# A change to a kernel

A Trainium2 kernel in raw Bass. Each change is traced through the code before it is run; then its result is given, and at the end why.

## The inputs

From the reference program:

~~~python
D_MODEL = 1024
BATCH = 1
SEQ = 1024
DEPTH = 1
DEC_BATCH = 8
DEC_SEQ = 1
PAST_LEN = 8192
PAGE_SIZE = 128
MIX_WIDTH = D_MODEL
HEAD_DIM = 64
RWKV_WIDTH = MIX_WIDTH // 2
RWKV_HEADS = RWKV_WIDTH // HEAD_DIM
RWKV_DECAY_LORA = 64
RWKV_A_LORA = 64
RWKV_GATE_LORA = 128
RWKV_GN_EPS = 64e-5
SWA_WIDTH = MIX_WIDTH - RWKV_WIDTH
SWA_HEADS = SWA_WIDTH // HEAD_DIM
SWA_KV_HEADS = 2
SWA_GROUP = SWA_HEADS // SWA_KV_HEADS
WINDOW = 128
ROPE_THETA = 10000.0
ATTN_SCALE = HEAD_DIM ** -0.5
D_FF = 2816
CONV_WIDTH = 3
NORM_EPS = 1e-6
MASK_VALUE = -1e30
RWKV_SIZES = (RWKV_WIDTH, RWKV_WIDTH, RWKV_WIDTH, RWKV_DECAY_LORA, RWKV_A_LORA, RWKV_GATE_LORA)
RWKV_COLS = sum(RWKV_SIZES)
SWA_SIZES = (SWA_WIDTH, SWA_KV_HEADS * HEAD_DIM, SWA_KV_HEADS * HEAD_DIM)
PROJ_COLS = RWKV_COLS + sum(SWA_SIZES)
kernel_name = 'hymba_rwkv7_swa_sink_convffn_step'
~~~

The reference program's inputs, by name, type and shape:

~~~text
x_prompt: float32 [1, 1024, 1024]
x_sample: float32 [8, 1, 1024]
state_rwkv_wkv: float32 [1, 8, 8, 64, 64]
state_rwkv_shift: float32 [1, 8, 1792]
cache_swa_k: float32 [1, 8, 128, 2, 64]
cache_swa_v: float32 [1, 8, 128, 2, 64]
state_ffn_conv: float32 [1, 8, 2, 5632]
c_prompt: float32 [1, 1024]
c_sample: float32 [8, 1024]
w_ada: float32 [1, 1024, 6144]
b_ada: float32 [1, 6144]
norm_pre_mix: float32 [1, 1024]
norm_post_mix: float32 [1, 1024]
norm_pre_ffn: float32 [1, 1024]
norm_post_ffn: float32 [1, 1024]
w_in: float32 [1, 1024, 2560]
rwkv_mu: float32 [1, 1792]
rwkv_w0: float32 [1, 512]
rwkv_w_up: float32 [1, 64, 512]
rwkv_a0: float32 [1, 512]
rwkv_a_up: float32 [1, 64, 512]
rwkv_g_up: float32 [1, 128, 512]
rwkv_k_k: float32 [1, 512]
rwkv_k_a: float32 [1, 512]
rwkv_r_k: float32 [1, 8, 64]
rwkv_ln_w: float32 [1, 512]
rwkv_ln_b: float32 [1, 512]
swa_sinks: float32 [1, 8]
w_out: float32 [1, 1024, 1024]
ffn_w_up: float32 [1, 1024, 5632]
ffn_conv_w: float32 [1, 3, 5632]
ffn_conv_b: float32 [1, 5632]
ffn_w_down: float32 [1, 2816, 1024]
~~~

## The kernel

This version passes the check below. Parts that the changes do not touch are left out, as marked.

~~~python
from contextlib import ExitStack
import numpy as np
import concourse.bass as bass
from concourse import mybir
F32 = mybir.dt.float32
F32R = mybir.dt.float32r
U32 = mybir.dt.uint32
BF16 = mybir.dt.bfloat16
ALU = mybir.AluOpType
ACT = mybir.ActivationFunctionType
AX = mybir.AxisListType
P = 128
D = 1024
KD = D // P
T = 1024
NS = 8
N = T + NS
SL = N // 3
# ... lines 19 to 25 left out
HALF, FULL = KD // 2, KD - 2
PAIRS = FC // 2
CW = 3
C = 64
# ... lines 30 to 39 left out
BLK = 16
# ... lines 41 to 46 left out
PARAMS = [("b_ada", 48), ("norm_pre_mix", 8), ("norm_post_mix", 8), ("norm_pre_ffn", 8),
# ... lines 48 to 57 left out
PARAM_AT, PARAM_N = columns(PARAMS)
def build_program(nc, io):
    ctx = ExitStack()
    with ctx:
# ... lines 62 to 75 left out
        (cst, low16, par, mod, cT, cTs, shift_st, tail_shift), LORA_AT = place([
            ("cst", [P, CONST_N], F32), ("low16", [P, BLK, BLK], U32), ("par", [P, PARAM_N], F32),
            ("mod", [P, 48, 9], F32), ("cT", [P, KD, 9], F32), ("cTs", [P, KD, 32], F32),
            ("shift_st", [P, RC, NS], F32), ("tail_shift", [P, RC, NS + 1], F32)], 0)
        (lora, g_up, gs1, gs2, gate, eps, sc_mod), at = place([
            ("lora", [P, RW], F32), ("g_up", [P, RW], F32),
            ("gs1", [P, KD, 9], F32), ("gs2", [P, KD, 9], F32), ("gate", [P, 2, KD, 9], F32),
            ("eps", [P, 6], F32),
            ("sc_mod", [P, 4], F32)], LORA_AT)
        PT0 = (at + 63) // 64 * 64
        (PT,), REM = place([("PT", [P, PC, PW], F32)], PT0)
        (xT,), _ = place([("xT", [P, KD, N], F32)], PT0 + 12 * PW * 4)
        (XS,), RING = place([("XS", [P, KD, 2, N], F32R)], REM)
        (raw, spl), TMP = place([("raw", [P, 4, D], F32), ("spl", [P, 2, 2, D], F32R)], RING)
        (spl_third,), _ = place([("spl_third", [P, 2, D], F32R)], PT0 + 4 * 4 * PW)
        (rs,), _ = place([("rs", [P, N], F32)], TMP)
# ... lines 92 to 186 left out
        ps = ctx.enter_context(nc.psum_tensor("ps", [P, 8, 512], F32))
# ... lines 188 to 192 left out
        def params(name):
            return par[:, PARAM_AT[name][0]:PARAM_AT[name][1]]
# ... lines 195 to 202 left out
        def one(ap, index):
            return ap[bass.ds(index, 1)].rearrange("o p n -> (o p) n")
        sqA = [PT[:, 0, 0:N], PT[:, 1, 0:N]]
        sqA_sum = PT[:, 2, 0:N]
        ones, ident, bones = const("ones"), const("ident"), const("headsum")
# ... lines 208 to 211 left out
        dve_step, act_step = sem("dve_step"), sem("act_step")
        consts_in, small_out = sem("consts_in"), sem("small_out")
        x_in = [sem(f"x_in{i}") for i in range(4)]
        raw_in = [sem(f"raw_in{i}") for i in range(4)]
        zeros_set, silu_c, ada_used, mod_ready = sem("zeros_set"), sem("silu_c"), sem("ada_used"), sem("mod_ready")
        sq_ready, sumsq_ready, std_ready = sem("sq_ready"), sem("sumsq_ready"), sem("std_ready")
        sq_used = sem("sq_used")
        h_ready, h_hi, h_lo = sem("h_ready"), sem("h_hi"), sem("h_lo")
        w_hi, w_lo = sem("w_hi"), sem("w_lo")
        proj_ready, proj_out = sem("proj_ready"), sem("proj_out")
        S = {}
# ... lines 223 to 239 left out
        QUARTERS = ("p1a", "p2a", "Q", "EO", "AR")
# ... lines 241 to 288 left out
        SIGNALS = {
# ... lines 290 to 292 left out
            "unit_act": {"values": ["v_tokens"], "low": ["diag_out"], "p1b": ["bt_out"], "p0": ["at_out"], "p2b": ["kt_out"],
                         "W1": ["w1_out"], "spread": ["d_ready", "dt_ready"], "X": ["x_out"], "Q": ["q_out"],
                         "EO": ["e_out", "o_part"]},
            "unit_dve": {"low": ["md_out", "low_out"], "nbt": ["nbt_out"], "mnk": ["mkt_out", "nkt_out"],
# ... lines 297 to 310 left out
                        COUNTS.setdefault(name, []).append(total)
                        HOME[name] = group
        def signal(name):
            return s(HOME[name])
        def nth(name, count):
            return s(HOME[name]), COUNTS[name][count - 1]
        def s(name):
            if name not in S:
                S[name] = sem(name)
# ... lines 320 to 325 stand in the diff
        LANDED = [(t, k) for h in range(2) for t in range(2) for k in range(HALF * h, HALF * h + HALF)] + TAIL[2 * KD:]
        BANKS = (2, 3, 4, 5, 6, 7, 0, 1)
        def out_thirds(t, n=KD - 1):
            return 2 * t + n - FULL + 1
        def of_third(t, k):
            return KD * t + k + 1
        SUMMED = (KD - 1, KD - 1, KD - 3)
        ADDED, added = {}, 0
        for t, k in LANDED:
# ... lines 335 to 350 left out
        WEIGHTS = ("B1", "T12", "B2", "T34")
# ... lines 352 to 371 left out
        def raw7(n, x):
            slot = 2 * (n % 2) + x
            return raw3[:, slot] if slot < 3 else raw_last[:]
        RAW_USED = [(ADA_A + ADA_B + PC) // 4 + len(range(2 + (slot + 2) % 4, KD, 4)) for slot in range(4)]
        def raw7_in(n, x):
            slot = 2 * (n % 2) + x
            return raw_in[slot], 16 * (RAW_USED[slot] + n // 2)
# ... lines 379 to 389 left out
        def _(sp):
            def dma(dst, src, signal):
                return nc.sync.dma_start(dst, src).then_inc(signal, 16)
            dma(cT[:], io["cT"], s("c_in"))
            for n in range(4):
                dma(raw[:, n], io["ada"][n], raw_in[n])
            dma(cst[:], io["consts"], consts_in)
            dma(par[:], io["params"], consts_in)
            for i in range(4):
                dma(xT[:, 2 * i:2 * i + 2], io["xT"][:, 2 * i:2 * i + 2], x_in[i])
# ... lines 400 to 418 stand in the diff
                    load(io["ada"][ADA_A + n + 4 - PC], n % 4, w_lo, n + 1)
                if ORDER[n] in ROTATED:
                    sp.wait_ge(proj_out, n + 1)
                    if rotations:
                        sp.wait_ge(s("rotated"), rotations)
                    rotations += 1
                    x = PT[:, ORDER[n], PO:PW]
                    for q in range(4):
                        dma(dif[32 * q:32 * q + 32, 1], x[32 * (q ^ 1):32 * (q ^ 1) + 32], s("swapped"))
            sp.wait_ge(s("shifted"), RC)
            dma(io["o_shift"], tail_shift[:], small_out)
            dma(io["o_ks"][:, 0:P - 1, :], io["cache_k"][:, 1:P, :], s("cache_out"))
            dma(io["o_vs"][:, 0:P - 1, :], io["cache_v"][:, 1:P, :], s("cache_out"))
            sp.wait_ge(s("kvrow_ready"), 1)
            dma(io["o_ks"][:, P - 1, :], kvrow[:, 0, :], s("cache_out"))
            dma(io["o_vs"][:, P - 1, :], kvrow[:, 1, :], s("cache_out"))
            dma(io["o_kvp"], PT[:, 18:20, PW - NS - P:PW - NS], s("kvp_out"))
            sp.wait_ge(s("cache_out"), 64)
            dma(Kf[:], io["o_ks"].rearrange("b s d -> s b d"), s("cache_in"))
            dma(Vf[:], io["o_vs"].rearrange("b s d -> s b d"), s("cache_in"))
            with sp.Fori(0, (ADA_B - 4) // 4) as i:
                for j in range(4):
                    load(one(io["ada"], i * 4 + (ADA_A + 4 + j)), j, ada_used, i * 4 + (ADA_A + 1 + j))
            def state(j):
# ... lines 443 to 445 left out
                dma(io["o_wkvp"][:, j], ST[:, NCH - 1], s("states_out"))
# ... lines 447 to 454 left out
            dma(sWKV, io["wkv"].rearrange("p (v k) -> p v k", k=HD), s("wkv_in"))
# ... lines 456 to 460 left out
            for n in range(2):
                dma(out_raw[:, n], io["w_out"][n], s("first_out"))
            sp.wait_ge(s("sample_o"), 1)
            dma(io["o_wkvs"], sWKV, s("wkvs_out"))
# ... lines 465 to 471 left out
            for n in range(2, KD):
                if n >= 6:
                    sp.wait_ge(w_lo, PC + n - 3)
# ... lines 475 to 477 left out
            sp.wait_ge(s("sample_norm"), SAMPLE_AT["low"])
            dma(X2[:], io["xT"], s("x2_in"))
            sp.wait_ge(w_lo, PC + KD)
            def tile(src, slot, count):
                if count is not None:
                    sp.wait_ge(s("w3_lo"), count)
                dma(raw3[:, slot], src, s(f"raw3_in{slot}"))
            for m, c in enumerate((0, FC, 1, FC + 1)):
                if m == 3:
                    for t in range(3):
                        sp.wait_ge(s("x1_low"), t + 1)
                        sp.wait_ge(s("x1_high"), HALF * (t + 1))
# ... lines 490 to 509 left out
            def load_down(q):
# ... lines 511 to 516 left out
                tiles = io["down"][2 * p:2 * p + 2].rearrange("f p c -> p f c")
                if g < 2:
                    dma(w[:, :, 0:HALF * P], tiles[:, :, HALF * P * g:HALF * P * g + HALF * P], down_in(q)[0])
                else:
                    dma(w[:], tiles, down_in(q)[0])
# ... lines 522 to 535 left out
            for q in range(3 * PAIRS):
# ... lines 537 to 539 left out
                elif q == 4:
                    sp.wait_ge(s("conv_done"), 2 * FC)
                    dma(io["o_tail"], ftail[:], small_out)
                    dma(io["o_prev"], conv_st[:, 1], small_out)
# ... lines 544 to 547 left out
                    dma(X1[q - 5], x1_dram[:, :, THIRDS[q - 5]], s("x1_in"))
            for n, (t, k) in enumerate(TAIL):
                if sums_on_pool(t, k):
                    sp.wait_ge(s("y_summed"), sums_before(t, k, True) + 1)
                else:
                    sp.wait_ge(s("y_ready"), sums_before(t, k, False) + 1)
                dma(io["o_y"][:, k, THIRDS[t]], acc[:, k, THIRDS[t]], s("y_out"))
            sp.wait_ge(s("y_out"), 16 * len(TAIL))
            sp.wait_ge(small_out, 16 * 3)
# ... lines 557 to 568 stand in the diff
                pe.wait_ge(s("ada_row"), g + 1)
                for i in range(4):
                    mm = nc.tensor.matmul(ps[:, bank, at + i * 9:at + i * 9 + 9], ada_row[:, i * P:(i + 1) * P],
                                          const("pick9"), start=True, stop=True)
                mm.then_inc(s("ada_turned"), 1)
            def product(bank_set, w, x, x_ready=None, order=range(KD)):
                for k in order:
                    if x_ready is not None:
                        pe.wait_ge(*x_ready(k))
                    for n, (a, b) in enumerate(((0, 0), (0, 1), (1, 0))):
                        for t in range(3):
                            mm = nc.tensor.matmul(ps[:, 3 * bank_set + t, 0:SL], w[:, a, k * P:(k + 1) * P],
                                                  x[:, k, b, t * SL:(t + 1) * SL],
# ... lines 582 to 607 stand in the diff
                        pe.wait_ge(w_lo, n + 1)
# ... lines 609 to 614 stand in the diff
                product(n % 2, split_of(n), XS[:]).then_inc(proj_ready, 1)
            pe.wait_ge(s("late_in"), 16 * 4)
            pe.wait_ge(s("rotated"), 5)
            for n in range(2):
                for i in range(4):
                    mm = nc.tensor.transpose(ps[:, 6 + n, i * P:(i + 1) * P],
                                             PT[:, 19, PO + (4 * n + i) * P:PO + (4 * n + i + 1) * P], ident)
                mm.then_inc(s("v_turns"), 1)
            pe.wait_ge(proj_out, PC)
            def scores(i):
# ... lines 625 to 627 left out
                for j in range(4):
                    for kv in range(2):
                        h = slice(HD * kv, HD * kv + HD)
# ... lines 631 to 668 left out
            def piece_of(piece, j, x):
                half = x // 2 if piece in QUARTERS else x
                first = x % 2 == 0 or piece not in QUARTERS
                par, n = j % 2, half_count(j, half)
# ... lines 673 to 959 left out
            def out_rows(n, rows):
                bank_set = n % 2
                for k in rows:
                    if n == 0:
                        if k == 0:
                            pe.wait_ge(s("sample_norm"), SAMPLE_AT["low"])
# ... lines 966 to 974 left out
            pe.wait_ge(w_lo, PC + 1)
# ... lines 976 to 982 left out
            pe.wait_ge(w_lo, PC + 2)
# ... lines 984 to 987 left out
            for n in range(2, FULL):
                pe.wait_ge(w_lo, PC + n + 1)
                pe.wait_ge(s("out_out"), n - 1)
                product(n % 2, spl[:, n % 2], XS[:]).then_inc(s("out_ready"), 1)
# ... lines 992 to 1023 left out
            for t in range(3):
                for n in range(FULL, KD):
                    if t == 0:
                        pe.wait_ge(w_lo, PC + n + 1)
# ... lines 1028 to 1038 left out
            for m in range(2, 4):
                pe.wait_ge(s("w3_lo"), m + 1)
                pe.wait_ge(s("up_out"), m - 1)
                product(m % 2, spl3[:, m % 3], XS[:]).then_inc(s("ffn_mm"), 1)
# ... lines 1043 to 1062 left out
            def up_pair(n):
                first = n == 2
# ... lines 1065 to 1106 left out
            def down(q):
# ... lines 1108 to 1110 left out
                for x in range(KD):
                    if p == 0:
                        bank_free(g, x)
                    for f in range(2):
                        for term, (a, b) in enumerate(TERMS):
                            if g < 2:
                                t, at = x // HALF, (HALF * f + x % HALF) * P
# ... lines 1118 to 1132 left out
        def _(act):
            mark = [0]
            def link(ins):
                mark[0] += 1
                ins.then_inc(act_step, 1)
                act.wait_ge(act_step, mark[0])
            def inverse_root(dst, src, bias, scale):
                link(nc.scalar.activation(dst, src, ACT.Ln, bias=bias, scale=scale))
# ... lines 1141 to 1143 left out
            nc.scalar.activation(cTs[:, :, 0:9], cT[:], ACT.Silu).then_inc(silu_c, 1)
            nc.scalar.preload_act_table_set(LOG_EXP)
            def ada_out(g, bank):
                act.wait_ge(ada_used, 4 * (g + 1))
                if g >= 1:
                    act.wait_ge(s("ada_turned"), g)
                nc.scalar.activation(ada_row[:], ps[:, bank, :], ACT.Copy).then_inc(s("ada_row"), 1)
            for k in range(KD):
                if k >= 2:
                    act.wait_ge(sq_used, k - 1)
                if k % 2 == 0:
                    act.wait_ge(x_in[k // 2], 16)
                nc.scalar.activation(sqA[k % 2], xT[:, k], ACT.Square).then_inc(sq_ready, 1)
            act.wait_ge(zeros_set, 1)
# ... lines 1158 to 1173 stand in the diff
            act.wait_ge(raw_in[2], (ADA_A // 4 + 1) * 16)
            nc.scalar.activation(spl_third[:, 0], raw[:, 2], ACT.Copy).then_inc(w_hi, 1)
            for n in range(PC):
                if 1 <= n < PC - 2:
                    act.wait_ge(proj_ready, n + 1)
                    act.wait_ge(raw_in[(n + 2) % 4], ((ADA_A + n + 2) // 4 + 1) * 16)
                    whi(n % 2, (n + 2) % 4)
                evac(n)
                if n == 10:
# ... lines 1183 to 1189 left out
            for n in range(2):
                act.wait_ge(s("v_turns"), n + 1)
                nc.scalar.activation(VA[:, 4 * n:4 * n + 4, :], ps[:, 6 + n, :].rearrange("p (i c) -> p i c", c=P),
                                     ACT.Copy).then_inc(s("v_turned"), 1)
            act.wait_ge(s("kvrow_turned"), 1)
            nc.scalar.activation(kvrow[:], ps[0:NS, 6, 0:2 * P].rearrange("p (i c) -> p i c", c=P),
                                 ACT.Copy).then_inc(s("kvrow_ready"), 1)
            def exps(u):
# ... lines 1198 to 1200 left out
                for j in range(4):
                    nc.scalar.activation(S4[:, u % 4, j, lo:], S4[:, u % 4, j, lo:], ACT.Exp, bias=nm[:, u % 4, j:j + 1],
                                         accum_out=den[:, u % 4, j:j + 1])
                nc.scalar.activation(sk[:, u % 4, :], sk[:, u % 4, :], ACT.Exp).then_inc(s("exped"), 1)
            def move(u):
# ... lines 1206 to 1209 left out
                kt = slice(1, 2) if i == 0 else slice(0, 2)
                nc.scalar.activation(PR[:, u % 2, :, kt, :],
                                     ps[:, 4:6, :].rearrange("p b (j k c) -> p (b j) k c", k=2, c=P)[:, :, kt, :],
                                     ACT.Copy).then_inc(s("probs_turned"), 1)
            def mixed_out(i):
                act.wait_ge(s("valued"), i + 1)
                nc.scalar.activation(PT[:, 14:18, PO + i * P:PO + (i + 1) * P],
                                     ps[:, 6, :].rearrange("p (j c) -> p j c", c=P),
                                     ACT.Copy).then_inc(s("mixed"), 1)
            def piece_of(piece, j, x):
                half = x // 2 if piece in QUARTERS else x
                par, n = j % 2, half_count(j, half)
# ... lines 1222 to 1257 left out
                elif piece == "floor":
                    if x != 2:
                        act.wait_ge(*nth("p_norm", j + 1))
                        nc.scalar.activation(slices(F3), ps[:, 4:7, 0:SL], ACT.Relu, bias=eps[:, 3:4]).then_inc(signal("k_floor"), 1)
# ... lines 1262 to 1264 left out
                    nc.scalar.activation(F3, F3, ACT.Ln, bias=eps[:, 2:3], scale=1.0).then_inc(signal("k_log"), 1)
# ... lines 1266 to 1281 left out
                elif piece == "values":
# ... lines 1283 to 1285 left out
                    nc.scalar.activation(vTm.rearrange("p (e z u) c -> p z e (u c)", e=2, z=2),
                                         ps[:, 4:6, :].rearrange("p z (e x) -> p z e x", e=2), ACT.Copy).then_inc(signal("v_tokens"), 1)
                elif piece == "turn_sample":
                    act.wait_ge(s("smp_turns"), 1)
                    nc.scalar.activation(SM48, ps[0:48, 6, :], ACT.Copy).then_inc(s("sm48_ready"), 1)
# ... lines 1291 to 1294 left out
                elif piece == "p1b":
                    act.wait_ge(*nth("p0_mm", n))
                    nc.scalar.activation(by_parity(bT[par][:, u]), narrow(half, 0), ACT.Copy).then_inc(signal("bt_out"), 1)
                elif piece == "p0":
                    act.wait_ge(*nth("p0_mm", n))
                    nc.scalar.activation(by_parity(VI[:, 0, u]), narrow(half, 1), ACT.Copy).then_inc(signal("at_out"), 1)
# ... lines 1301 to 1314 left out
                elif piece == "X":
                    act.wait_ge(*nth("X_mm", n))
                    nc.scalar.activation(by_parity(MP[:, u]), narrow(half, 0), ACT.Copy).then_inc(signal("x_out"), 1)
# ... lines 1318 to 1321 left out
                elif piece == "EO":
# ... lines 1323 to 1326 left out
                    nc.scalar.activation(ET[:, u], out[:, :, par], ACT.Copy).then_inc(signal("e_out"), 1)
                    o = PT[:, 8 + j, PO + half * 512:PO + half * 512 + 512].rearrange("p (u z c) -> p z u c", z=2, c=C)
                    nc.scalar.activation(o, by_parity(out[:, :, 1 - par]), ACT.Copy).then_inc(signal("o_part"), 1)
            FIRST = {1: [("decay", 1)], 2: [("rate", 1), ("rate", 2)], 3: [("floor", 1), ("floor", 2)],
                     4: [("root", 2), ("expr", 2)], 6: [("exps", 2)]}
            def first(i, part):
# ... lines 1333 to 1348 left out
            def sample_attention(n):
                if n == 0:
                    act.wait_ge(s("sample_att"), ATT_AT["keys_turned"])
                    nc.scalar.activation(KTs[:], ps[:, 4:6, :].rearrange("p b (i c) -> p (b i) c", c=P),
                                         ACT.Copy).then_inc(s("sample_att"), 1)
                elif n == 1:
                    act.wait_ge(s("sample_att"), ATT_AT["scored"])
                    nc.scalar.activation(sS[:].rearrange("p (b v g) -> p v b g", v=2, g=4),
                                         ps[:, 6:8, 0:32].rearrange("p v (b g) -> p v b g", g=4), ACT.Copy).then_inc(s("sample_att"), 1)
# ... lines 1358 to 1361 left out
                elif n == 3:
                    act.wait_ge(s("sample_att"), ATT_AT["probs_turned"])
                    nc.scalar.activation(sPT[:], ps[:, 7, 0:64], ACT.Copy).then_inc(s("sample_att"), 1)
                elif n == 4:
                    act.wait_ge(s("sample_att"), ATT_AT["valued"])
                    nc.scalar.activation(PT[:, 14:18, PO + T:PW], ps[:, 7, 0:32].rearrange("p (b j) -> p j b", j=4),
                                         ACT.Copy).then_inc(s("sample_att"), 1)
# ... lines 1369 to 1382 left out
            def mix_hi_a(k):
                if k == 4:
                    act.wait_ge(*nth("ar_out", 2 * NJ))
                nc.scalar.activation(XS[:, k, 0], PT[:, 10 + k, PO:PW], ACT.Copy).then_inc(s("mix_hi_a"), 1)
            def mix_hi_r(j):
                act.wait_ge(s("gated"), j + 1)
                nc.scalar.activation(XS[:, j, 0, 0:T], PT[:, j, PO:PO + T], ACT.Copy).then_inc(s("mix_hi_r"), 1)
# ... lines 1390 to 1405 left out
            def hi_samples():
                act.wait_ge(s("sample_norm"), SAMPLE_AT["y"])
                act.wait_ge(s("gated"), 3)
                nc.scalar.activation(XS[:, 0:NJ, 0, T:N], SCEN, ACT.Copy).then_inc(s("sample_norm"), 1)
            def whi_out(n):
                if n < 2:
                    act.wait_ge(s("first_out"), 32)
                    if n == 1:
                        act.wait_ge(w_lo, PC + 1)
                    nc.scalar.activation(spl[:, n, 0], out_raw[:, n], ACT.Copy).then_inc(w_hi, 1)
                else:
                    early = 1 if n % 4 < 2 else 0
                    act.wait_ge(raw_in[n % 4], ((ADA_A + ADA_B + PC + n) // 4 + 1 - early) * 16)
# ... lines 1419 to 1471 left out
            def x1_square(t, u):
                if u < 2:
                    act.wait_ge(s("x1_low"), t + 1)
                else:
                    act.wait_ge(s("x1_high"), HALF * t + 2 * u - 2)
# ... lines 1477 to 1491 left out
            def w3(m_slot, in_count, used):
                act.wait_ge(s(f"raw3_in{m_slot}"), in_count * 16)
                if used is not None:
                    act.wait_ge(s("ffn_mm"), used)
                nc.scalar.activation(spl3[:, m_slot, 0], raw3[:, m_slot], ACT.Copy).then_inc(s("w3_hi"), 1)
# ... lines 1497 to 1535 left out
            def evac_up(c, chunk, job, bank_set):
                act.wait_ge(s("ffn_mm"), job)
                nc.scalar.activation(slices(U[:, c]), three(bank_set), ACT.Copy)
                nc.scalar.activation(slices(Z[:, c]), three(bank_set), ACT.Identity, **tap(chunk)).then_inc(s("up_out"), 1)
            def sum_high(dst, src, biases, first):
                act.wait_ge(s("s_sum"), first)
                if biases is None:
                    nc.scalar.activation(dst[:, :, 0], src, ACT.Copy).then_inc(s("h2_hi"), 1)
                else:
                    for k in range(HALF):
                        nc.scalar.activation(dst[:, k, 0], src[:, k], ACT.Identity, bias=biases[k]).then_inc(s("h2_hi"), 1)
            def weights_hi(n, name):
                slot = WEIGHTS.index(name)
                if n == 2:
                    act.wait_ge(s("h2_lo"), 3 * KD + 10)
                else:
                    act.wait_ge(*product_done(n - 1, ("P2", "P5", "P3", "P4")[slot]))
                if slot in (0, 2):
                    act.wait_ge(*raw7_in(n, slot // 2))
                    src = raw7(n, slot // 2)
                else:
                    act.wait_ge(*weight_sum(n, slot + 1))
                    src = TS[:, slot - 1:slot + 1].rearrange("p i c -> p (i c)")
                nc.scalar.activation(OPS[:, slot, 0], src, ACT.Copy).then_inc(s("w7_hi"), 1)
            def block_out(n, name, dst):
                act.wait_ge(*product_done(n, name))
                nc.scalar.activation(dst, ps[:, product_bank(n, name), 0:SL], ACT.Copy).then_inc(s("block_copy"), 1)
            def scale_z(c, chunk):
                nc.scalar.activation(Z[:, c], U[:, c], ACT.Identity, **tap(chunk)).then_inc(s("z_scaled"), 1)
# ... lines 1565 to 1594 left out
            def down_high(q):
# ... lines 1596 to 1609 left out
                else:
                    nc.scalar.activation(OPS[:, i], W_RAW[q % 3][:], ACT.Copy).then_inc(s("down_hi"), 1)
                act.wait_ge(*gates_in(q))
                nc.scalar.activation(G_SPLIT[q % 3][:, 0:w, 0], G_RAW[q % 3][:, 0:w], ACT.Copy).then_inc(s("down_hi"), 1)
# ... lines 1614 to 1666 left out
        def _(pool):
# ... lines 1668 to 1674 left out
            def small_copies(j):
                pool.wait_ge(*nth("kf", j + 1))
                pool.wait_ge(*nth("kk", j + 1))
                for n, src in ((0, F3), (2, F4(j)), (3, F1), (4, PT[:, j, PO:PW]), (5, PT[:, 8 + j, PO:PW])):
                    ins = nc.gpsimd.tensor_copy(SMP[:, j, n, :], src[:, T:N])
                ins.then_inc(s("smp_ready"), 1)
            def whole_decay(j):
# ... lines 1682 to 1684 left out
                nc.gpsimd.tensor_tensor(Aff[j % 2], const("eye").unsqueeze(1).broadcast_to([P, NCH, C]),
                                        R[j % 2][:, :, C - 1:C].broadcast_to([P, NCH, C]), ALU.mult).then_inc(s("aff"), 1)
# ... lines 1687 to 1740 left out
            pool.wait_ge(s("x1_high"), 3 * HALF)
# ... lines 1742 to 1756 left out
            def weight_sums(n):
# ... lines 1758 to 1764 left out
                nc.gpsimd.tensor_tensor(TS[:, 0], zb[:, 0:H4], za[:, 0:H4], ALU.subtract).then_inc(s("t_sum"), 1)
                pool.wait_ge(*weight_sum(n, 1))
                nc.gpsimd.tensor_tensor(TS[:, 1], zb[:, H4:D], TS[:, 0], ALU.subtract).then_inc(s("t_sum"), 1)
                if n > 2:
                    pool.wait_ge(*weights_low(n - 1, "T34"))
                nc.gpsimd.tensor_tensor(TS[:, 2], zb[:, H4:D], zb[:, 0:H4], ALU.subtract).then_inc(s("t_sum"), 1)
                pool.wait_ge(*weight_sum(n, 2))
                nc.gpsimd.tensor_tensor(TS[:, 3], za[:, H4:D], TS[:, 1], ALU.subtract).then_inc(s("t_sum"), 1)
            for n in range(2, FC):
                weight_sums(n)
            def tail_sum(t, k):
                total, own = sqF[:, THIRDS[t]], tail_square(landed(t, k) - 1)
                pool.wait_ge(s("sq_c"), landed(t, k))
                if k == 0:
                    nc.gpsimd.tensor_copy(total, own).then_inc(s("sq_added"), 1)
                else:
                    pool.wait_ge(s("sq_added"), ADDED[t, k - 1])
                    nc.gpsimd.tensor_tensor(total, total, own, ALU.add).then_inc(s("sq_added"), 1)
# ... lines 1783 to 1799 left out
        def _(dve):
            mark, past = [0], [0]
            def link(ins):
                mark[0] += 1
                ins.then_inc(dve_step, 1)
                dve.wait_ge(dve_step, mark[0] + past[0])
            nc.vector.memset(cTs[:], 0.0).then_inc(s("pads_zero"), 1)
# ... lines 1807 to 1810 left out
            dve.wait_ge(consts_in, 16 * 2)
            for k in range(KD):
                dve.wait_ge(sq_ready, k + 1)
                if k == 0:
                    nc.vector.tensor_copy(sqA_sum, sqA[0]).then_inc(sq_used, 1)
                else:
                    dve.wait_ge(sq_used, k)
                    nc.vector.tensor_tensor(sqA_sum, sqA_sum, sqA[k % 2], ALU.add).then_inc(sq_used, 1)
            dve.wait_ge(std_ready, 1)
            def modulation(first, count, bank):
                dve.wait_ge(s("ada_turned"), (first + count) // 4)
                a = PARAM_AT["b_ada"][0] + first
                return nc.vector.tensor_tensor(mod[:, first:first + count, :],
                                               ps[:, bank, 0:count * 9].rearrange("p (n c) -> p n c", c=9),
                                               par[:, a:a + count].unsqueeze(2).broadcast_to([P, count, 9]), ALU.add)
            def norm_scale(out, name, chunk):
# ... lines 1827 to 1854 stand in the diff
            def rotate(c, n):
                x = PT[:, c, PO:PW]
                link(nc.vector.tensor_tensor(dif[:, 0], x, rope[:, 0], ALU.mult))
                dve.wait_ge(s("swapped"), 64 * (n + 1))
                link(nc.vector.tensor_tensor(dif[:, 1], dif[:, 1], rope[:, 1], ALU.mult))
                nc.vector.tensor_tensor(x, dif[:, 0], dif[:, 1], ALU.add).then_inc(s("rotated"), 1)
            def shift(c):
                x, d = PT[:, c, PO:PW], dif[:, 0]
                nc.vector.tensor_copy(tail_shift[:, c], PT[:, c, PW - NS - 1:PW])
                nc.vector.tensor_tensor(d[:, 0:T], PT[:, c, PO - 1:PO - 1 + T], PT[:, c, PO:PO + T], ALU.subtract)
                link(nc.vector.tensor_tensor(d[:, T:N], shift_st[:, c], PT[:, c, PO + T:PW], ALU.subtract))
                nc.vector.scalar_tensor_tensor(x, d, param("rwkv_mu", c), x, ALU.mult, ALU.add).then_inc(s("shifted"), 1)
            shifts = 0
            for n in range(PC):
                if n == 0:
                    dve.wait_ge(w_hi, 3)
                    nc.vector.tensor_tensor(spl_third[:, 1], raw[:, 2], spl_third[:, 0].bitcast(F32), ALU.subtract).then_inc(w_lo, 1)
                    dve.wait_ge(s("late_in"), 16 * 4)
                elif n + 2 < PC:
                    dve.wait_ge(w_hi, n + 3)
                    w_low(n % 2, (n + 2) % 4).then_inc(w_lo, 1)
# ... lines 1876 to 1894 left out
            def mask_max(u):
# ... lines 1896 to 1900 left out
                win = const("window")[:, lo:].unsqueeze(1).broadcast_to([P, 4, 2 * P - lo])
# ... lines 1902 to 1924 left out
            def piece_of(piece, j, x):
                half = x // 2 if piece in QUARTERS else x
                par, n = j % 2, half_count(j, half)
# ... lines 1928 to 1969 left out
                elif piece == "ends":
                    dve.wait_ge(*nth("alpha", j + 1))
                    dve.wait_ge(s("aff"), j + 1)
                    nc.vector.tensor_tensor(R[par], unit(r), R[par], ALU.mult).then_inc(signal("ends_ready"), 1)
# ... lines 1974 to 1986 left out
                    nc.vector.tensor_tensor(MkT[:, u], two_wide(half)[:, :, 1 - par], all8(const("after")), ALU.mult
                                            ).then_inc(signal("mkt_out"), 1)
# ... lines 1989 to 2021 left out
                elif piece == "AR":
                    dve.wait_ge(*nth("AR_mm", n))
                    for z in range(2):
                        dst = AFF_R[par][:, :, 8 * half + z:8 * half + 8:2].rearrange("p x u c -> p u x c")
                        ins = nc.vector.tensor_tensor(dst, ps[:, 2 * half + z, :].rearrange("p (u x s) -> p u x s", x=2, s=C), dst,
                                                      ALU.add)
                    ins.then_inc(signal("ar_out"), 1)
            nc.vector.tensor_scalar(sc_mod[:], params("rwkv_k_a"), -1.0, 1.0, ALU.mult, ALU.add).then_inc(s("sc_ready"), 1)
# ... lines 2030 to 2032 left out
            for i in range(NT):
                if i >= 1:
                    modulation(ADA_A + 4 * i - 4, 4, 7).then_inc(s("mod_added"), 1)
# ... lines 2036 to 2045 left out
            modulation(ADA_A + ADA_B - 4, 4, 7).then_inc(s("mod_added"), 1)
# ... lines 2047 to 2066 left out
            def outer(j, half):
                first = C if half == 0 else 0
# ... lines 2069 to 2071 left out
                nc.vector.tensor_tensor(o, ps[:, 7, first:512], o, ALU.add).then_inc(s("o_done"), 1)
            def sample(n):
# ... lines 2074 to 2082 left out
                elif n == 4:
                    nc.vector.tensor_tensor(sWKV, sWKV, sTmp, ALU.subtract).then_inc(s("sample_step"), 1)
# ... lines 2085 to 2130 left out
            def low_out(n):
                dve.wait_ge(w_hi, PC + n + 1)
                if n < 2:
                    nc.vector.tensor_tensor(spl[:, n, 1], out_raw[:, n], spl[:, n, 0].bitcast(F32), ALU.subtract).then_inc(w_lo, 1)
                else:
                    w_low(n % 2, n % 4).then_inc(w_lo, 1)
# ... lines 2137 to 2189 left out
            def out_gated(t, n):
# ... lines 2191 to 2193 left out
                ins = nc.vector.tensor_scalar(MO[:, n, t * SL:t * SL + w], src[:, 0:w], gate[:, 0, n, 0:1], None, ALU.mult)
                if t == 2:
                    link(ins)
                    ins = nc.vector.tensor_tensor(MO[:, n, T:N], src[:, w:SL], gate[:, 0, n, 1:9], ALU.mult)
                ins.then_inc(s("out_out"), 1)
# ... lines 2199 to 2209 left out
            def low3(slot, count):
                dve.wait_ge(s("w3_hi"), count)
                nc.vector.tensor_tensor(spl3[:, slot, 1], raw3[:, slot], spl3[:, slot, 0].bitcast(F32),
                                        ALU.subtract).then_inc(s("w3_lo"), 1)
# ... lines 2214 to 2218 left out
            def normed(t):
# ... lines 2220 to 2222 left out
                if t == 2:
                    mo = MO[:, :, T:N]
                    dve.wait_ge(s("x1_low"), 3)
                    dve.wait_ge(s("x1_high"), 3 * HALF)
# ... lines 2227 to 2229 left out
                for k in range(KD):
                    if k == 0:
                        dve.wait_ge(s("x1_low"), t + 1)
                    elif k >= HALF:
                        dve.wait_ge(s("x1_high"), HALF * t + k - HALF + 1)
                    own = slice(t * SL, t * SL + w)
# ... lines 2236 to 2255 left out
            nc.vector.tensor_tensor(sc_mod[:], mod[:, 24:28, 0], mod[:, 28:32, 0], ALU.add).then_inc(s("sum_bias"), 1)
# ... lines 2257 to 2266 left out
            def conv(c, chunk, ready, count):
                dve.wait_ge(s(ready), count)
# ... lines 2269 to 2281 left out
            def sum_low(dst, src, biases, at):
# ... lines 2283 to 2286 left out
                if biases is None:
                    dve.wait_ge(s("h2_hi"), 3 * KD + at + 1)
                    nc.vector.tensor_tensor(dst[:, :, 1], src, dst[:, :, 0].bitcast(F32), ALU.subtract).then_inc(s("h2_lo"), 1)
            def weights_lo(n, name):
                slot = WEIGHTS.index(name)
                dve.wait_ge(*weights_high(n, name))
                src = raw7(n, slot // 2) if slot in (0, 2) else TS[:, slot - 1:slot + 1].rearrange("p i c -> p (i c)")
                nc.vector.tensor_tensor(OPS[:, slot, 1], src, OPS[:, slot, 0].bitcast(F32), ALU.subtract).then_inc(s("w7_lo"), 1)
# ... lines 2295 to 2399 left out
def _consts():
# ... lines 2401 to 2416 left out
    low = np.arange(BLK)[:, None] > np.arange(BLK)[None, :]
# ... lines 2418 to 2444 left out
    a["w_in"] = _tiles(v["w_in"][0][:, cols])[list(ORDER)]
# ... lines 2446 to 2489 left out
def kernel(**inputs):
# ... lines 2491 to 2494 left out
    io = {n: nc.dram_tensor(n, a.shape, mybir.dt.from_np(a.dtype), kind="ExternalInput").ap()
          for n, a in arrays.items()}
    for n, shape in OUTPUTS:
        io[n] = nc.dram_tensor(n, shape, F32, kind="ExternalOutput").ap()
# ... lines 2499 to 2501 left out
~~~

## The check

Each version is built for the chip and then run in the instruction-level simulator with its race detector on. The run must end, and the outputs must be finite and agree with the reference within bounds. A version can fail by a data race, a semaphore race, a deadlock, NaN or inf, wrong values, a read of memory that it has not written, or a refusal by the build. The simulator fills memory that was never written with NaN and refuses most reads of bytes that still belong to an earlier tile. The race detector takes semaphore waits and drains, with what follows from them, as order. Queue order serves between TensorE's matmuls and transposes, except in the row-tile case below; on another engine it does not order a compute instruction's write after an earlier compute instruction's read, whatever the distance. It also counts as data races, when nothing orders them, two engines on one PSUM bank and 32-partition quadrant, reads included; two matmuls from different row tiles of one tiling mode into one bank and quadrant; and two Pool instructions in which different Q7 cores both read or both write the same 16 partitions, the cores being counted from each operand's start partition. A wait on an engine's compute instruction covers its earlier compute instructions. Most reads of SBUF or PSUM bytes last written under another tensor's name are refused, padding included.

## Change 1, to the kernel above

~~~diff
--- before.py
+++ after.py
@@ -320,6 +320,9 @@
             return S[name]
         ADA_A, ADA_B = 16, 32
         THIRDS = [slice(t * SL, t * SL + SL) for t in range(3)]
+        GROUPS = (0, 2, 1, 3)
+        def ada_at(m):
+            return 4 * GROUPS[m // 4] + m % 4
         def split_of(n):
             return spl_third[:] if n == 2 else spl[:, n % 2]
         TAIL = [(t, k) for t in range(3) for k in range(KD)]
@@ -400,19 +403,25 @@
             def load(tile, slot, used, count):
                 sp.wait_ge(used, count)
                 dma(raw[:, slot], tile, raw_in[slot])
-            def tiles(name, first, count, used):
-                with sp.Fori(0, (count - first) // 4) as i:
-                    for j in range(4):
-                        load(one(io[name], i * 4 + (first + j)), j, used, i * 4 + (first - 3 + j))
-            tiles("ada", 4, ADA_A, ada_used)
-            for n in range(4):
-                load(io["w_in"][n], n, ada_used, ADA_A - 3 + n)
+            for m in range(4, 8):
+                load(io["ada"][ada_at(m)], m % 4, ada_used, m - 3)
+            for n in range(2):
+                load(io["w_in"][n], n, ada_used, 5 + n)
+            for m in range(8, ADA_A):
+                if m in (10, 11):
+                    load(io["ada"][ada_at(m)], (m + 2) % 4, w_lo, m - 9)
+                else:
+                    load(io["ada"][ada_at(m)], (m + 2) % 4, ada_used, m - 1 if m < 10 else m - 3)
+            for n in range(2, 4):
+                load(io["w_in"][n], n, ada_used, ADA_A - 5 + n)
                 if n == 2:
                     dma(rope, io["rope"], s("rope_in"))
             for dst, src in ((shift_st, "shift_st"), (low16, "low16"), (lora, "lora"), (g_up, "g_up")):
                 dma(dst[:], io[src], s("late_in"))
             rotations = 0
             for n in range(PC):
+                if n < 2:
+                    sp.wait_ge(ada_used, ADA_A - 1 + n)
                 if n + 4 < PC:
                     load(io["w_in"][n + 4], n % 4, w_lo, n + 1)
                 else:
@@ -557,12 +566,13 @@
             sp.wait_ge(s("kvp_out"), 16)
         @block.tensor
         def _(pe):
-            def ada_tile(n, bank, loads):
-                pe.wait_ge(raw_in[n % 4], loads * 16)
+            def ada_tile(n, bank, loads, slot=None):
+                slot = n % 4 if slot is None else slot
+                pe.wait_ge(raw_in[slot], loads * 16)
                 for x in range(2):
                     k = n % 4 * 2 + x
                     strip = slice(32 * (k % 4), 32 * (k % 4) + 32)
-                    mm = nc.tensor.matmul(ps[strip, bank, :], cTs[:, k, :], raw[:, n % 4, x * 512:(x + 1) * 512],
+                    mm = nc.tensor.matmul(ps[strip, bank, :], cTs[:, k, :], raw[:, slot, x * 512:(x + 1) * 512],
                                           start=(k < 4), stop=(k >= 4))
                 mm.then_inc(ada_used, 1)
             def ada_turn(g, bank, at):
@@ -582,26 +592,13 @@
                                                   start=(k == order[0] and n == 0), stop=(k == order[-1] and n == 2))
                 return mm
             pe.wait_ge(silu_c, 1)
-            for g in range(ADA_A // 4):
-                for x in range(4):
-                    ada_tile(4 * g + x, 6 + g % 2, g + 1)
-                if g == 1:
-                    pe.wait_ge(consts_in, 16 * 2)
-                    pe.wait_ge(sq_used, KD)
-                    for t in range(3):
-                        mm = nc.tensor.matmul(ps[:, 3 + t, 0:SL], ones, sqA_sum[:, t * SL:(t + 1) * SL], start=True,
-                                              stop=True)
-                    mm.then_inc(sumsq_ready, 1)
-                if g >= 1:
-                    ada_turn(g - 1, 0, (g - 1) * 36)
-            ada_turn(ADA_A // 4 - 1, 0, ADA_A * 9 - 36)
             def product_row(n, k):
                 for term, (a, b) in enumerate(((0, 0), (0, 1), (1, 0))):
                     for t in range(3):
                         mm = nc.tensor.matmul(ps[:, 3 * n + t, 0:SL], spl[:, n, a, k * P:(k + 1) * P], XS[:, k, b, THIRDS[t]],
                                               start=(k == 0 and term == 0), stop=(k == KD - 1 and term == 2))
                 return mm
-            for k in range(KD):
+            def first_row(k):
                 pe.wait_ge(h_lo, k + 1)
                 for n in range(2):
                     if k == 0:
@@ -609,6 +606,34 @@
                     mm = product_row(n, k)
                     if k == KD - 1:
                         mm.then_inc(proj_ready, 1)
+            def turn_group(g):
+                ada_turn(g, 6, GROUPS[g] * 36)
+            def late_tile(m):
+                ada_tile(m, 7, (m + 2) // 4 + 1, (m + 2) % 4)
+            for m in range(4):
+                ada_tile(m, 6, 1)
+            for m in range(4, 8):
+                ada_tile(m, 7, 2)
+            pe.wait_ge(consts_in, 16 * 2)
+            pe.wait_ge(sq_used, KD)
+            for t in range(3):
+                mm = nc.tensor.matmul(ps[:, 3 + t, 0:SL], ones, sqA_sum[:, t * SL:(t + 1) * SL], start=True, stop=True)
+            mm.then_inc(sumsq_ready, 1)
+            turn_group(0)
+            turn_group(1)
+            late_tile(8)
+            late_tile(9)
+            first_row(0)
+            late_tile(10)
+            late_tile(11)
+            first_row(1)
+            turn_group(2)
+            for m in range(12, ADA_A):
+                late_tile(m)
+            first_row(2)
+            turn_group(3)
+            for k in range(3, KD):
+                first_row(k)
             for n in range(2, PC):
                 pe.wait_ge(w_lo, n + 1)
                 pe.wait_ge(proj_out, n - 1)
@@ -1158,16 +1183,17 @@
             ada_out(0, 6)
             act.wait_ge(sumsq_ready, 1)
             inverse_root(slices(rs[:]), three(1), eps[:, 0:1], 1.0 / D).then_inc(std_ready, 1)
-            for g in range(1, ADA_A // 4):
-                ada_out(g, 6 + g % 2)
+            ada_out(1, 7)
             def whi(slot2, slot4):
                 nc.scalar.activation(spl[:, slot2, 0], raw[:, slot4], ACT.Copy).then_inc(w_hi, 1)
             for n in range(2):
-                act.wait_ge(raw_in[n], (ADA_A // 4 + 1) * 16)
+                act.wait_ge(raw_in[n], 3 * 16)
                 whi(n, n)
             for k in range(KD):
                 act.wait_ge(h_ready, k + 1)
-                nc.scalar.activation(XS[:, k, 0], xT[:, k], ACT.Copy).then_inc(h_hi, 1)
+                nc.scalar.activation(XS[:, k, 0], xT[:, k], ACT.Identity, bias=mod[:, k, 0:1]).then_inc(h_hi, 1)
+                if k in (1, 2):
+                    ada_out(k + 1, 7)
             def evac(n):
                 act.wait_ge(proj_ready, n + 1)
                 nc.scalar.activation(slices(PT[:, ORDER[n], PO:PW]), three(n % 2), ACT.Copy).then_inc(proj_out, 1)
@@ -1827,28 +1853,46 @@
                 link(nc.vector.tensor_scalar(out[:], mod[:, chunk:chunk + KD, :], 1.0, None, ALU.add))
                 link(nc.vector.tensor_tensor(out[:], out[:], params(name).unsqueeze(2).broadcast_to([P, KD, 9]),
                                              ALU.mult))
-            for k in range(KD):
-                ins = nc.vector.tensor_tensor(xT[:, k], xT[:, k], rs[:], ALU.mult)
-            link(ins)
-            link(modulation(0, ADA_A, 0))
-            norm_scale(gs1, "norm_pre_mix", 8)
             def w_low(slot2, slot4):
                 return nc.vector.tensor_tensor(spl[:, slot2, 1], raw[:, slot4], spl[:, slot2, 0].bitcast(F32),
                                                ALU.subtract)
             def low(k):
                 dve.wait_ge(h_hi, k + 1)
-                nc.vector.tensor_tensor(XS[:, k, 1], xT[:, k], XS[:, k, 0].bitcast(F32),
-                                        ALU.subtract).then_inc(h_lo, 1)
+                nc.vector.scalar_tensor_tensor(XS[:, k, 1], xT[:, k], mod[:, k, 0:1], XS[:, k, 0].bitcast(F32),
+                                               ALU.add, ALU.subtract).then_inc(h_lo, 1)
             xs = xT[:, :, T:N]
-            link(nc.vector.tensor_tensor(xs, xs, gs1[:, :, 1:9], ALU.mult))
-            link(nc.vector.tensor_tensor(xs, xs, mod[:, 0:KD, 1:9], ALU.add))
+            link(nc.vector.tensor_tensor(xs, xs, rs[:, T:N].unsqueeze(1).broadcast_to([P, KD, NS]), ALU.mult))
+            def add_group(g):
+                n = 4 * GROUPS[g]
+                a = PARAM_AT["b_ada"][0] + n
+                link(nc.vector.tensor_tensor(mod[:, n:n + 4, :],
+                                             ps[:, 6, n * 9:n * 9 + 36].rearrange("p (n c) -> p n c", c=9),
+                                             par[:, a:a + 4].unsqueeze(2).broadcast_to([P, 4, 9]), ALU.add))
+            def half_ready(i):
+                k = slice(HALF * i, HALF * i + HALF)
+                dve.wait_ge(s("ada_turned"), 2 * i + 2)
+                add_group(2 * i)
+                add_group(2 * i + 1)
+                own = gs1[:, k]
+                link(nc.vector.tensor_scalar(own, mod[:, KD + HALF * i:KD + HALF * i + HALF, :], 1.0, None, ALU.add))
+                link(nc.vector.tensor_tensor(own, own, params("norm_pre_mix")[:, k].unsqueeze(2).broadcast_to([P, HALF, 9]),
+                                             ALU.mult))
+                link(nc.vector.tensor_tensor(xs[:, k], xs[:, k], own[:, :, 1:9], ALU.mult))
+                link(nc.vector.tensor_tensor(xs[:, k], xs[:, k], mod[:, k, 1:9], ALU.add))
+                link(nc.vector.tensor_tensor(xs[:, k], xs[:, k], mod[:, k, 0:1].broadcast_to([P, HALF, NS]), ALU.subtract))
+            dve.wait_ge(w_hi, 1)
+            w_low(0, 0).then_inc(w_lo, 1)
+            half_ready(0)
             for k in range(KD):
-                nc.vector.tensor_scalar(xT[:, k, 0:T], xT[:, k, 0:T], gs1[:, k, 0:1], mod[:, k, 0:1],
-                                        ALU.mult, ALU.add).then_inc(h_ready, 1)
-                if k < 2:
-                    dve.wait_ge(w_hi, k + 1)
-                    w_low(k, k).then_inc(w_lo, 1)
-                if k >= 1:
+                if k == HALF:
+                    low(k - 1)
+                    half_ready(1)
+                nc.vector.scalar_tensor_tensor(xT[:, k, 0:T], xT[:, k, 0:T], gs1[:, k, 0:1], rs[:, 0:T], ALU.mult, ALU.mult
+                                               ).then_inc(h_ready, 1)
+                if k == 0:
+                    dve.wait_ge(w_hi, 2)
+                    w_low(1, 1).then_inc(w_lo, 1)
+                elif k != HALF:
                     low(k - 1)
             low(KD - 1)
             dve.wait_ge(h_lo, KD)
~~~

### Trace

1. The diff, hunk by hunk.
   - `GROUPS` and `ada_at` are new index helpers.
   - SP: new order of raw slots for `ada` and `w_in`, using `raw_in`, `ada_used`, `w_lo`. Two waits are added at n < 2.
   - PE `ada_tile`: gains a `slot` argument.
   - PE: the ada loop is removed. `first_row`, `turn_group` (bank 6) and `late_tile` (bank 7) are interleaved.
   - ACT: `ada_out(1, 7)`; `whi` waits for 48; Identity with a `mod` bias; `ada_out(k + 1, 7)` after k = 1, 2.
   - DVE: `add_group` and `half_ready`; `rs` is read inside the k loop; the bias moves out of `xT`.

2. Slot ledger.
   - Slot 0 receives ada m=0, m=4, w0, m=10, m=14, w4.
   - Slot 1 receives m=1, 5, w1, 11, 15, w5.
   - Slot 2 receives m=2, 6, 8, 12, w2; slot 3 receives 3, 7, 9, 13, w3.
   - `late_tile` waits for load (m + 2)//4 + 1: m=8 gives slot 2, load 3; m=10 gives slot 0, load 4; m=12 gives slot 2, load 4; m=15 gives slot 1, load 5. All match.
   - w0 and w1 are third loads, matching `3 * 16`. w2 is the fifth, matching the kept 80. w4 is the sixth, and (16+2+2)//4+1 = 6. Later totals such as `RAW_USED` are unchanged.

3. Does any load overwrite a live slot?
   - w0 waits for `ada_used` 5 (m=4 done), w1 for 6.
   - m=8 waits for 7 (m=6), m=9 for 8.
   - m=10 waits for `w_lo` 1, which DVE raises on its read of raw slot 0, after `w_hi` 1. m=11 waits for `w_lo` 2.
   - m=12..15 wait for 9, 10, 11, 12, the counts of tiles 8 to 11.
   - w2 waits for 13, w3 for 14.
   - w4 has only `w_lo` 1 in `load`, which no longer protects tile 14. The added `sp.wait_ge(ada_used, ADA_A - 1 + n)` gives 15, then 16 for w5.
   - The Trainium skill (DMA page) warns that two DMAs in flight on one semaphore make an intermediate wait unsound. Here every next load on a slot follows a consumer that has met the former full count, so no two are in flight together.

4. Are the tile contents right? m=4..7 load ada 8..11, m=8..11 load 4..7, m=12..15 load 12..15. `ada_tile` takes k from m % 4 and so gets the right quarter of D. `turn_group(1)` writes at 2·36 = 72, and `add_group(1)` has n = 8 and reads 72:108 into `mod` 8:12. Half 0 therefore has shift chunks 0..3 and scale chunks 8..11; half 1 has 4..7 and 12..15.

5. Accumulation across the interleave. Late tiles 8 and 9 write k = 0..3 with start on strips 0..3 of bank 7. `first_row(0)` uses banks 0 to 5. Tiles 10 and 11 then add k = 4..7 to bank 7. By the Trainium skill's PSUM page, start clears only its bank and quadrants, so bank 7's partial sums survive. The turns in bank 6 are single start/stop matmuls, and a later start clears bits, not data, so the group 0 columns survive group 1.

6. PSUM conflicts.
   - Bank 6: ACT reads it in `ada_out(0, 6)`. PE's turn 0 waits for `ada_row` 1, and turn 1 for `ada_row` 2. DVE reads after `ada_turned` 2. Turn 2 comes after `first_row(1)`, which waits for `h_lo` 2, raised after DVE's linked reads. DVE's second read waits for `ada_turned` 4. PE's next printed use of bank 6 is far later, after `h_lo` 8.
   - Bank 7: tile 8 follows turn 1 (`ada_row` 2, so `ada_out(1, 7)` is done). Tile 12 follows turn 2 (`ada_row` 3).
   - Banks 3 to 5: ACT's `inverse_root` read precedes `std_ready`, which DVE passes before any `h_lo`.
   - `ada_row`: `ada_out(2)` waits for `ada_turned` 2, `ada_out(3)` for 3. No overwrite of a live row by this route.

7. Can it deadlock?
   - PE tiles 0..7 need only SP loads and `silu_c`. ACT gives `ada_row` 1, `std_ready`, then `ada_row` 2 with turn 0 done. Turn 1 gives `ada_turned` 2.
   - ACT raises `w_hi` 1 and 2. DVE raises `w_lo` 1, finishes `half_ready(0)`, then `h_ready` 1, `w_lo` 2, `h_ready` 2. ACT raises `h_hi` 1, 2.
   - DVE `low(0)` gives `h_lo` 1; PE runs row 0 and tiles 10, 11 (`ada_used` 12). ACT's `ada_out(2)` passes.
   - `h_ready` 3 does not depend on it, and `low(1)` needs only `h_hi` 2. Row 1 and turn 2 follow, then tiles 12..15. ACT has raised `h_hi` 3 before `ada_out(3)`, so row 2 runs too, then turn 3 gives `ada_turned` 4.
   - At k = 4 DVE runs `low(3)`, needing `h_hi` 4, which ACT raises after `ada_out(3)`. That needs 16 tiles and turn 3's predecessor only. `half_ready(1)` then proceeds.
   - At k = 5 `low(4)` follows `h_ready` 6; at the end `low(7)` gives `h_lo` 8. No cycle.

8. Values. Prompt columns: `xT` = x·gs·rs; ACT writes hi = xT + shift, DVE writes (xT + shift) − hi. Sample columns: x·rs·gs_s + shift_s − shift_0, and both paths add shift_0 back. Nothing is added twice. `low(4)` is skipped at k = HALF but called at k = 5, while `low(3)` is called once before `half_ready(1)`. All eight occur.

9. Ordering within DVE and against ACT. Each small step in `half_ready` is linked, so `mod` and `gs1` are complete before their scalar reads. The `h_ready` instruction writes `xT[:, k, 0:T]`; `low(k)` reads it after `h_hi`, which ACT raised after waiting on `h_ready`. ACT's bias reads chunk k, while `add_group(2)` writes chunks 4..7 before `h_ready` 5. ACT's Squares of `xT` precede `std_ready`.

10. Operands. `scalar_tensor_tensor` with a [P,1] pointer scalar is already used in `shift`. The float32r result with a `bitcast(F32)` input keeps the form of the old subtract. ACT Identity with a bias into the float32r operand occurs in `sum_high`. Broadcasts [P,4,1] to [P,4,8] and `rs` [P,1,8] to [P,8,8] are well formed.

11. Longer life of `rs` (at `TMP`). Does the `rope` DMA, now released at `ada_used` 13, land on it? In the passing kernel that DMA waited only for `ada_used` 15, which no DVE read of `rs` preceded by any wait, so an overlap would have raced there already. ACT's `spl_third` write follows `h_ready` 8, the last `rs` read. PT evacuation follows `h_lo` 8.

12. `XS` is now written while `ada_row` is still in use. The placement of `ada_row` is in left-out lines, so an alias with `XS` cannot be settled; no printed line shows one.

13. Weighing. Counts, banks, values and wait order all close. The riskiest new access is the load of w4 into slot 0 after late tile 14, closed by `sp.wait_ge(ada_used, ADA_A - 1 + n)`. What remains is the unseen placement. The forecast is a pass.

Verdict before the run: it passes the check (chance of passing: 84 in 100).

### Result

The version passed the check.

## Why change 1 passed

A near version failed with a data race:

~~~text
PsumBankConflict: PSUM bank conflict (core 0): DVE READ(ps) and the earlier PE WRITE(ps) both use PSUM bank 6, partitions 0-31, and nothing orders them: the earlier instruction is PE instruction #27 and engine DVE is only synchronized with PE instructions through #23.
Prior Instruction I-767 :  PE Matmult out=[dt.float32@ps_set+3171:[[4096, 128], [1, 9]]] in=[dt.float32@cst_49_set+128:[[909, 128], [1, 9]], dt.float32@ada_row_71_set+384:[[512, 128], [1, 128]]] start_tensor_calc=True stop_tensor_calc=True tile_size=(128, 128) tile_position=(0, 0)  update:S[ada_turned]++1
[cut]
~~~

From that version to this one:

~~~diff
--- before.py
+++ after.py
@@ -1864,5 +1864,4 @@
             link(nc.vector.tensor_tensor(xs, xs, rs[:, T:N].unsqueeze(1).broadcast_to([P, KD, NS]), ALU.mult))
             def add_group(g):
-                dve.wait_ge(s("ada_turned"), g + 1)
                 n = 4 * GROUPS[g]
                 a = PARAM_AT["b_ada"][0] + n
@@ -1872,4 +1871,5 @@
             def half_ready(i):
                 k = slice(HALF * i, HALF * i + HALF)
+                dve.wait_ge(s("ada_turned"), 2 * i + 2)
                 add_group(2 * i)
                 add_group(2 * i + 1)
~~~

The change packs all four turned groups into bank 6 at different columns: `ada_turn(g, 6, GROUPS[g] * 36)`. Disjoint columns are not enough. The check counts two engines on one PSUM bank and 32-partition quadrant as a race, and the Trainium skill's PSUM page gives the same rule for the chip. Nothing makes `turn_group(1)` wait for DVE's read of group 0, so in this kernel DVE must not read group 0 until both are done. The line that secures this is `dve.wait_ge(s("ada_turned"), 2 * i + 2)`, ahead of both `add_group` calls: 2 for the first half, 4 for the second. `turn_group(2)` cannot start during the first reads, because `first_row(1)` before it needs `h_lo` at 2, which DVE raises after `half_ready(0)`.

The near version waited inside `add_group` for `g + 1`, so group 0 was read at count 1. Its message names bank 6 and PE #27, a matmul writing at element 3171 = 6·512 + 99, and 99 = 2·36 + 27: the last matmul of `turn_group(1)`. DVE was ordered only through #23, four matmuls earlier, the end of `turn_group(0)`. Moving the wait out and raising it removes that overlap. A chip run of either version is not run.

The trace in hindsight. The forecast was right. Step 6 decided it with "DVE reads after `ada_turned` 2" and "DVE's second read waits for `ada_turned` 4", together with `h_lo` 2 ahead of `turn_group(2)`. Step 13 ranked the w4 load as the riskiest access; the near run instead shows the bank 6 wait as a real breaking point.
Step 8 is false where it says "`low(4)` is skipped at k = HALF": with HALF = 4 the call there is `low(3)`, made once before `half_ready(1)`, and the `elif` only prevents its repetition; all eight calls do occur.
Step 12 rested on left-out placement lines, and step 11 inferred from the passing kernel that `rope`, whose placement is left out, does not overlap `rs`. The pass shows no checked race in either place.

To carry over. When several groups of matmul output are gathered into one PSUM bank and another engine reads them group by group, check that each read waits for every write to the same bank and 32-partition quadrants that may be in flight, not only for its own columns, and that the next write there waits for the read.
